# A change to a kernel

A Trainium2 kernel in Tile. Each change is traced through the code before it is run; then its result is given, and at the end why.

## The inputs

From the reference program:

~~~python
D_MODEL = 1024
BATCH = 1
SEQ = 1024
DEPTH = 1
HG_EXPAND = 128
HG_HEADS = D_MODEL // HG_EXPAND
HG_DK = HG_EXPAND
HG_DV = D_MODEL // HG_HEADS
HG_QK = HG_HEADS * HG_DK
HG_WIDTH = HG_HEADS * HG_DV
HG_CHUNK = 64
RET_HEADS = D_MODEL // 256
RET_DK = D_MODEL // RET_HEADS
RET_DV = 2 * RET_DK
RET_QK = RET_HEADS * RET_DK
RET_WIDTH = RET_HEADS * RET_DV
RET_CHUNK = 128
ROPE_BASE = 10000.0
D_FF = 4 * D_MODEL
DEEPNORM_ALPHA = (2 * DEPTH) ** 0.25
DEEPNORM_BETA = (8 * DEPTH) ** -0.25
LN_EPS = 1e-5
HEAD_NORM_EPS = 1e-6
ADA_SCALE = 0.1
IN_SIZES = (HG_QK, HG_QK, HG_WIDTH, HG_WIDTH,
            RET_QK, RET_QK, RET_WIDTH, RET_WIDTH,
            D_MODEL, D_MODEL)
IN_WIDTH = sum(IN_SIZES)
kernel_name = "hgrn2_retention_gated_hybrid_deepnorm_adaln"
_drawn_inputs = setup_inputs
def setup_inputs(seed: int = 0) -> dict:
    key = jax.random.key(seed)
    ks = jax.random.split(key, 20)
    f32 = jnp.float32
    def nrm(k, shape, scale):
        return jax.random.normal(k, shape, f32) * scale
    x = nrm(ks[0], (BATCH, SEQ, D_MODEL), 1.0)
    c = nrm(ks[1], (BATCH, D_MODEL), 1.0)
    positions = jnp.broadcast_to(jnp.arange(SEQ, dtype=jnp.int32), (BATCH, SEQ))
    lb_logits = nrm(ks[2], (DEPTH, HG_QK), 0.5)
    w_ada = nrm(ks[3], (DEPTH, D_MODEL, 6 * D_MODEL), ADA_SCALE * D_MODEL ** -0.5)
    b_ada = nrm(ks[4], (DEPTH, 6 * D_MODEL), 0.01)
    w_in = nrm(ks[5], (DEPTH, D_MODEL, IN_WIDTH), D_MODEL ** -0.5)
    w_pa = nrm(ks[6], (DEPTH, HG_WIDTH, D_MODEL), HG_WIDTH ** -0.5)
    w_pb = nrm(ks[7], (DEPTH, RET_WIDTH, D_MODEL), RET_WIDTH ** -0.5)
    w_o = nrm(ks[8], (DEPTH, D_MODEL, D_MODEL), DEEPNORM_BETA * D_MODEL ** -0.5)
    ln1_g = 1.0 + nrm(ks[9], (DEPTH, D_MODEL), 0.02)
    ln1_b = nrm(ks[10], (DEPTH, D_MODEL), 0.02)
    w_up = nrm(ks[11], (DEPTH, D_MODEL, D_FF), D_MODEL ** -0.5)
    b_up = nrm(ks[12], (DEPTH, D_FF), 0.02)
    w_down = nrm(ks[13], (DEPTH, D_FF, D_MODEL), DEEPNORM_BETA * D_FF ** -0.5)
    b_down = nrm(ks[14], (DEPTH, D_MODEL), 0.02)
    ln2_g = 1.0 + nrm(ks[15], (DEPTH, D_MODEL), 0.02)
    ln2_b = nrm(ks[16], (DEPTH, D_MODEL), 0.02)
    return {"x": x, "c": c, "positions": positions, "lb_logits": lb_logits,
            "w_ada": w_ada, "b_ada": b_ada, "w_in": w_in, "w_pa": w_pa, "w_pb": w_pb,
            "w_o": w_o, "ln1_g": ln1_g, "ln1_b": ln1_b, "w_up": w_up, "b_up": b_up,
            "w_down": w_down, "b_down": b_down, "ln2_g": ln2_g, "ln2_b": ln2_b}
def setup_inputs(seed=0):
    import zlib
    import numpy as np
    out = dict(_drawn_inputs(seed))
    spreads = {}
    factors = {'b_ada': 4.632,
     'ln1_g': 2.721,
     'ln1_b': 2.771,
     'b_up': 4.681,
     'b_down': 18.06,
     'ln2_g': 8.215,
     'ln2_b': 8.181}
    for name, (base, spread) in spreads.items():
        noise = np.random.default_rng([zlib.crc32(name.encode()), seed]).standard_normal(out[name].shape)
        drawn = base * np.exp(spread * noise) if base else spread * noise
        out[name] = __import__('jax').numpy.asarray(drawn.astype(out[name].dtype))
    for name, factor in factors.items():
        out[name] = (out[name] * factor).astype(out[name].dtype)
    return out
~~~

## The kernel

This version passes the check below. Parts that the changes do not touch are left out, as marked.

~~~python
import math
from contextlib import ExitStack
from itertools import chain, islice
import numpy as np
import concourse.bass as bass
import concourse.tile as tile
from concourse import mybir
F32 = mybir.dt.float32
F32R = mybir.dt.float32r
I32 = mybir.dt.int32
U8 = mybir.dt.uint8
AF = mybir.ActivationFunctionType
ALU = mybir.AluOpType
PSUM = bass.MemoryType.PSUM
DRAM = bass.MemoryType.DRAM
P = 128
T = 1024
D = 1024
KT = D // P
HH = 8
RH = 4
DFF = 4 * D
FT = DFF // P
ALPHA = 2.0 ** 0.25
LN_EPS = 1e-5
HEAD_EPS = 1e-6
C_HQ, C_HF, C_HI, C_HG = 0, 1024, 2048, 3072
C_RQ, C_RK, C_RV, C_RG = 4096, 5120, 6144, 8192
C_GA, C_GB = 10240, 11264
B_ADA, B_C, B_G1, B_B1, B_UP, B_LB = 0, 48, 56, 64, 72, 104
N_ROWS = 112
S_SHIFT1, S_SCALE1, S_GATE1, S_SHIFT2, S_SCALE2, S_GATE2 = range(6)
K_ID, K_CAUSAL, K_THETA, K_VSC, K_OSC = 0, 128, 256, 257, 289
N_CONST = 321
DOWN_TAIL = 8
N_LARGE = 14
H_SIZES = (2, 8, 32)
N_MASK = P + 64 + 3 * 384
ADA_WITH = (1, 2)
# ... lines 40 to 46 stand in the diff
ADA_ORDER = [(s, g) for s in (S_GATE2, S_GATE1, S_SCALE2, S_SHIFT2) for g in range(4)]
H_DEFER = ((1, 2), (2, 3))
H_STEPS = 9
def constants():
    c = np.zeros((P, N_CONST), np.float32)
    c[:, K_ID:K_ID + P] = np.eye(P, dtype=np.float32)
    j = np.arange(P)[:, None]
    i = np.arange(P)[None, :]
    c[:, K_CAUSAL:K_CAUSAL + P] = (i >= j).astype(np.float32)
    lin = np.arange(P, dtype=np.float32) * np.float32(1.0 / (P - 1))
    lin[-1] = 1.0
    c[:, K_THETA] = (10000.0 ** (-lin.astype(np.float64))).astype(np.float32)
    lg = np.log1p(-np.exp2(np.float32(-5.0) - np.arange(RH, dtype=np.float32))).astype(np.float32)
    for h in range(RH):
        for n in range(T // P):
            t = n * P + np.arange(P)
            c[:, K_VSC + h * 8 + n] = np.exp(float(lg[h]) * (512 - t)) / 16.0
            c[:, K_OSC + h * 8 + n] = np.exp(float(lg[h]) * (t - 512))
    m = np.zeros((P, N_MASK), np.uint8)
    m[:, :P] = np.eye(P, dtype=np.float32)
    r = np.arange(64)[None, :]
    m[:, P:P + 64] = (j % 2 == 0) & (j // 2 == r)
    for n, s in enumerate(H_SIZES):
        half, quad = j // s % 4, j // (4 * s) == r // (2 * s)
        for i, f in enumerate((r // s % 2 * 2, 1, 0)):
            o = P + 64 + 384 * n + 128 * i
            m[:, o:o + 64] = m[:, o + 64:o + 128] = (half == f) & quad
    return c, m
def weave(a, b, na, nb):
    da = db = False
    ia = ib = 0
    while not (da and db):
        if not da and (db or ia * nb <= ib * na):
            ia += 1
            da = next(a, a) is a
        elif not db:
            ib += 1
            db = next(b, b) is b
def mix(*parts):
    order = sorted((a + (b - a) * (i + 0.5) / n, j) for j, (g, n, a, b) in enumerate(parts) for i in range(n))
    for _, j in order:
        next(parts[j][0], None)
def drain(g):
    for _ in g:
        pass
LINE = 256
# ... lines 93 to 95 left out
    def tile(self, shape, dtype=F32, **kw):
        n, size = math.prod(shape[1:]), 1 if dtype == U8 else 4
        full = -(-n * size // LINE) * LINE // size
        if full == n:
            return self.pool.tile(list(shape), dtype, **kw)
        t = self.pool.tile([shape[0], full], dtype, **kw)[:, :n]
        return t if len(shape) == 2 else t.rearrange("p (a b) -> p a b", a=shape[1])
class Trunk:
# ... lines 104 to 126 left out
    def e2(self, dt=F32):
        return self.xp.tile([P, 512], dt, tag="e", bufs=N_SMALL, name=self.uid("e"))
    def e4(self, dt=F32):
        return self.xp.tile([P, T], dt, tag="fk", bufs=4, name=self.uid("fk"))
# ... lines 131 to 139 left out
    def mm3(self, out, wh, wl, uh, ul, start, stop, more=False):
        mm = self.nc.tensor.matmul
        r = mm(out, wh, uh, start=start, stop=False, skip_group_check=more)
        mm(out, wh, ul, start=False, stop=False, skip_group_check=more)
        return r, mm(out, wl, uh, start=False, stop=stop, skip_group_check=more)
# ... lines 145 to 191 left out
    def specs_R(self, groups, extra):
        V = self.nc.vector
        flat = lambda a: a.rearrange("p (a b) -> p a b", a=4)
        lo, up = slice(0, 512), slice(512, 1024)
# ... lines 196 to 266 left out
    def _split_to(self, n):
        while self.w_split < min(n, len(self.w_tiles)):
# ... lines 269 to 287 left out
            elif place == "R":
                hi, lo = (self.wr.tile([P, 1024], F32R, tag="raw", bufs=4, name=self.uid("wr")) for _ in (0, 1))
            else:
                hi = self.wp.tile([P, 1024], F32R, tag="wh", bufs=3, name=self.uid("wh"))
                lo = self.wp.tile([P, 1024], F32R, tag="wl", bufs=3, name=self.uid("wl"))
# ... lines 293 to 296 left out
    def W(self, key, k=8, ahead=2):
        assert self.w_tiles[self.w_next][1] == key, (self.w_tiles[self.w_next][1], key)
        place = self.w_tiles[self.w_next][2]
        self._split_to(self.w_next + 1 + ahead)
        r = self.w_done.pop(self.w_next)
        self.w_next += 1
        if place in ("raw", "s"):
            return r
        hi, lo = r
        v = (lambda x: x.rearrange("p (k c) -> p k c", k=k))
        return v(hi), v(lo)
    def dense_T(self, wh, wl, half, rhs=None, tag="d"):
        rhs = rhs or self.ublk
        pd = self.ps(tag)
        for k in range(KT):
            uh, ul = rhs(k, half)
            self.mm3(pd, wh[:, k], wl[:, k], uh, ul, k == 0, k == KT - 1)
        return pd
# ... lines 315 to 320 left out
    def combos(self, Bf, tp):
# ... lines 322 to 328 left out
        yield from self.combine("T1", t1)
# ... lines 330 to 336 left out
        yield from self.combine("T2", t2)
        yield from self.combine("T3", t3)
        yield from self.combine("T4", t4)
    def product(self, pd, key, name, cb, first):
        wh, wl = self.W(key + (name,), ahead=4)
        uh, ul = self.cb[cb]
        for k in range(4):
            self.mm3(pd, wh[:, k], wl[:, k], uh[:, k], ul[:, k], first and k == 0, k == 3, more=not first)
    def et(self):
        return self.ev.tile([P, 512], F32, tag="e", bufs=self.e_bufs, name=self.uid("e"))
    def keep(self, src):
        t = self.et()
        self.nc.scalar.activation(t, src, AF.Copy)
        return t
    def seven(self, groups):
# ... lines 352 to 354 left out
        for g, (key, use) in enumerate(groups):
            def put(m, half, bank, kept):
                t = self.et()
                V.tensor_tensor(t, bank, kept, op=ALU.add)
# ... lines 359 to 380 left out
    def seven_rows(self, groups):
        V = self.nc.vector
        def product(banks, key, name, cb, first):
            uh, ul = self.cb[cb]
            for k in range(4):
                while self.w_tiles[self.w_next][1][0] == "ada":
                    self.ada_sum(*self.w_tiles[self.w_next][1][1:])
                wh, wl = (a.rearrange("p a b -> p (a b)") for a in self.W(key + (name, k), ahead=4))
                for tt in range(4):
                    ts = slice(tt * P, tt * P + P)
                    self.mm3(banks[tt], uh[:, k, ts], ul[:, k, ts], wh, wl, first and k == 0, k == 3, more=not first)
        def put(m, half, banks, kept):
            for tt in range(4):
                V.tensor_tensor(kept[tt], kept[tt], banks[tt], op=ALU.add)
                use(m, half, tt, kept[tt], False)
# ... lines 396 to 425 left out
    def use_rows(self, dst, silu):
        def use(m, half, tt, src, bank):
            n = 4 * half + tt
            t = src
            if silu:
                t = self.et()
                self.nc.scalar.activation(t, src, AF.Sigmoid)
                self.nc.vector.tensor_tensor(t, t, src, op=ALU.mult)
            elif bank:
# ... lines 435 to 437 left out
    def consts(self):
# ... lines 439 to 460 left out
        sg = self.small[:, 24:32]
        nc.scalar.activation(sg, c, AF.Sigmoid)
        self.cond = self.small[:, 32:40]
        nc.vector.tensor_tensor(self.cond, c, sg, op=ALU.mult)
# ... lines 465 to 478 left out
    def forget_bound(self):
# ... lines 480 to 484 left out
        self.lb = self.small[:, 56:64]
        nc.vector.tensor_tensor(self.lb, e, e, op=ALU.subtract)
        self.omlb = self.small[:, 64:72]
        nc.vector.tensor_scalar(self.omlb, self.lb, -1.0, 1.0, op0=ALU.mult, op1=ALU.add)
# ... lines 489 to 500 left out
    def start(self):
# ... lines 502 to 512 left out
        for gi, (k0, nk) in enumerate(groups):
# ... lines 514 to 524 left out
            elif gi == 4:
# ... lines 526 to 543 left out
        def turn(k, hf):
# ... lines 545 to 550 left out
            nc.scalar.activation(u, pt, AF.Identity,
                                 scale=self.mod[:, S_SCALE1 * 8 + k:S_SCALE1 * 8 + k + 1],
                                 bias=self.mod[:, S_SHIFT1 * 8 + k:S_SHIFT1 * 8 + k + 1])
# ... lines 554 to 559 left out
        wt = [self.W(("gb", 0, 0), ahead=0), self.W(("gb", 0, 1), ahead=0), self.W(("gb", 1, 0), ahead=0)]
        banks = [[self.ps("d"), self.ps("d")], [self.ps("d"), self.ps("a")], [self.ps("a"), self.ps("b")]]
        ada(1)
        done = 1
        for k in range(KT):
            if done + 1 < len(groups) and where[k][1] == 0 and where[k][0] + 2 > done:
                done += 1
                ada(done)
            for hf in (0, 1):
                if k + 1 < KT:
                    turn(k + 1, hf)
                if k == KT - 1:
                    break
                for (wh, wl), bk in zip(wt, banks):
                    self.mm3(bk[hf], wh[:, k], wl[:, k], *self.ublk(k, hf), k == 0, False)
            if k >= 4 and k < 7:
                next(combos)
        for j, ((wh, wl), bk) in enumerate(zip(wt, banks)):
            for hf in (0, 1):
                self.mm3(bk[hf], wh[:, k], wl[:, k], *self.ublk(k, hf), False, True)
            if j == 0:
                self._split_to(self.w_next + 1)
        self.forget_bound()
        self.tc.keep_in_program_order(nc.sync.dma_start(self.b12_d, Bf["B12"].rearrange("p k t -> p (k t)")))
        return banks, combos
    def start_end(self, banks, combos):
        nc = self.nc
        nc.gpsimd.dma_start(self.mask8, self.i["k_mask"])
        for m in range(4):
            if m == 3:
                wh, wl = self.W(("gb", 1, 1))
                banks.append([])
            for hf in (0, 1):
                if m == 3:
                    banks[3].append(self.dense_T(wh, wl, hf))
                sg = self.wp.tile([P, 512], F32, tag="gate", bufs=2, name=self.uid("gate"))
                nc.scalar.activation(sg, banks[m][hf], AF.Sigmoid)
                nc.gpsimd.dma_start(self.gb_d[m][:, hf * 512:hf * 512 + 512], sg)
        drain(combos)
    def use_gate(self, dst, silu):
        def use(m, half, src, bank):
            nc = self.nc
            t = self.et()
            nc.scalar.activation(t, src, AF.Sigmoid)
            if silu:
# ... lines 605 to 627 stand in the diff
            nc.gpsimd.dma_start(self.f_d[h][:, sl], f)
            nc.gpsimd.dma_start(self.k_d[h][:, sl], t)
        return use
    def use_turned(self, dst):
        kept = {}
        def use(m, half, src, bank):
            if m == 0:
                kept[half] = src
                return
            V = self.nc.vector
            sl = slice(half * 512, half * 512 + 512)
            pe, po = kept[half], src
            cos, sin = self.cos[:, sl], self.sin[:, sl]
            t = [self.et() for _ in range(3)]
            V.tensor_tensor(t[0], pe, cos, op=ALU.mult)
            V.tensor_tensor(t[1], pe, sin, op=ALU.mult)
            V.tensor_tensor(t[2], po, sin, op=ALU.mult)
            V.tensor_tensor(t[0], t[0], t[2], op=ALU.subtract)
            V.tensor_tensor(pe, po, cos, op=ALU.mult)
            V.tensor_tensor(t[1], t[1], pe, op=ALU.add)
            for e in (0, 1):
                self.nc.gpsimd.dma_start(dst[e * P:(e + 1) * P, sl], t[e])
        return use
    def reload(self):
        t = self.ut(F32)
# ... lines 653 to 662 stand in the diff
                yield from self.h_dense(p)
    def h_load(self, p, hd):
        nc = self.nc
        h = 2 * p + hd
        s = self.hst.setdefault(p, [dict(), dict()])[hd]
        s["q"], s["f"], s["k"] = self.hq[hd], self.e4(), self.e4()
# ... lines 669 to 698 stand in the diff
            s["v"] = v
        c0 = p % 2 * 256
        self.nc.sync.dma_start(v, self.hi_d[p // 2][:, c0:c0 + 256].rearrange("(t p) c -> p t c", p=P))
    def h_levels(self, p, hd):
        nc = self.nc
        h = 2 * p + hd
        s = self.hst[p][hd]
        q, f, k = s["q"], s["f"], s["k"]
        S = [self.hS[(2 * h + hf) % len(self.hS)] for hf in (0, 1)]
        V = nc.vector
        fv = f.rearrange("p (b two) -> p two b", two=2)
        V.tensor_tensor(q[:, 2], q[:, 1], fv[:, 1], op=ALU.mult)
        yield
        for bk in range(4):
            pa = self.ps("a", (P, 384)).rearrange("p (c b w) -> p c b w", c=2, w=3)
            for c in (0, 1):
                n = 2 * bk + c
                nc.tensor.matmul(pa[:, c].rearrange("p b w -> p w b"), k[:, n * P:(n + 1) * P], q[:, :, n * 64:(n + 1) * 64], start=True, stop=True)
            Sv = S[bk // 2][:, bk % 2 * 2:bk % 2 * 2 + 2, :].rearrange("p c (b two) -> p c b two", two=2)
            mk = self.mask8[:, :P].rearrange("p (b two) -> p b two", two=2).unsqueeze(1).to_broadcast([P, 2, 64, 2])
            V.copy_predicated(Sv, mk, pa[:, :, :, 0:2])
            V.copy_predicated(Sv[:, :, :, 1], self.mask8[:, P:P + 64].unsqueeze(1).to_broadcast([P, 2, 64]), pa[:, :, :, 2])
            if bk == 1:
                yield
        X = self.hX
        qp = X[:, 0]
        V.tensor_tensor(qp.rearrange("p (b two) -> p two b", two=2), q[:, 0::2],
                        fv[:, 0].unsqueeze(1).to_broadcast([P, 2, T // 2]), op=ALU.mult)
        ke = k.rearrange("p (b two) -> p two b", two=2)[:, 0]
        V.tensor_tensor(ke, ke, fv[:, 1], op=ALU.mult)
        Dt = self.hD[hd]
        V.tensor_tensor(Dt, fv[:, 0], fv[:, 1], op=ALU.mult)
        for ln, sz in enumerate(H_SIZES):
            B = T // (4 * sz)
            Xv = X.rearrange("p w (b f s) -> p w f b s", f=4, s=sz)
            kv = k.rearrange("p (b f s) -> p f b s", f=4, s=sz)
            Dv = Dt.rearrange("p (b f) -> p f b", f=4)
            D2 = self.xp.tile([P, 2 * B], F32, tag=f"D{2 * ln + 1}", bufs=1, name=self.uid("D"))
            last = sz == H_SIZES[-1]
            D4 = self.xp.tile([P, B], F32, tag=f"D{2 * ln + 2}", bufs=2 if last else 1, name=self.uid("D"))
            by = lambda d, *sh: (d if len(sh) == 2 else d.unsqueeze(1).to_broadcast([P, 2, B])).unsqueeze(len(sh)).to_broadcast([P, *sh])
            V.tensor_tensor(Xv[:, 1, 2], Xv[:, 0, 3], by(Dv[:, 2], B, sz), op=ALU.mult)
            V.tensor_tensor(Xv[:, 1, 1::2], Xv[:, :, 2], by(Dv[:, 1], 2, B, sz), op=ALU.mult)
            D2v = D2.rearrange("p (b two) -> p two b", two=2)
            V.tensor_tensor(D2v, Dv[:, 0::2], Dv[:, 1::2], op=ALU.mult)
            V.tensor_tensor(D4, D2v[:, 0], D2v[:, 1], op=ALU.mult)
            yield
            for bk in range(4):
                pa = self.ps("a", (P, 384))
                for c in (0, 1):
                    n = 2 * bk + c
                    mv = X[:, :, n * P:(n + 1) * P].rearrange("p w (b r) -> p b w r", r=4 * sz)[:, :, :, sz:]
                    nc.tensor.matmul(pa[:, c * 192:(c + 1) * 192].rearrange("p (b w r) -> p b w r", w=2, r=3 * sz),
# ... lines 752 to 758 stand in the diff
                        nc.scalar.activation(Sv[r0:r0 + 32, :, dst], qv[r0:r0 + 32, :, src], AF.Copy)
                    if bk == 1:
                        yield
                    continue
                for j, (dst, src) in enumerate(((Sv[:, :, 1::2], pv[:, :, 0, 0::2]), (Sv[:, :, 2:4], pv[:, :, :, 1]),
                                                (Sv[:, :, 2:4], pv[:, :, 1, 0::2]))):
                    o = P + 64 + 384 * ln + 128 * j
                    V.copy_predicated(dst, self.mask8[:, o:o + 128].rearrange("p (b two s) -> p b two s", two=2, s=sz), src)
                if bk == 1:
                    yield
            V.tensor_tensor(kv[:, 0::2], kv[:, 0::2], Dv[:, 1::2].unsqueeze(3).to_broadcast([P, 2, B, sz]), op=ALU.mult)
            V.tensor_tensor(kv[:, 0:2], kv[:, 0:2], by(D2v[:, 1], 2, B, sz), op=ALU.mult)
            if last:
                Q = s["Q"] = [self.e2() for _ in (0, 1)]
                for hf in (0, 1):
                    bs = slice(hf * B // 2, hf * B // 2 + B // 2)
                    Qv = Q[hf].rearrange("p (b f s) -> p f b s", f=4, s=sz)
                    nc.scalar.activation(Qv[:, 0], Xv[:, 0, 0, bs], AF.Copy)
                    V.tensor_tensor(Qv[:, 1], Xv[:, 0, 1, bs], by(Dv[:, 0, bs], B // 2, sz), op=ALU.mult)
                    V.tensor_tensor(Qv[:, 2:4], Xv[:, :, 2, bs], D2v[:, 0, bs].unsqueeze(1).to_broadcast([P, 2, B // 2]).unsqueeze(3).to_broadcast([P, 2, B // 2, sz]), op=ALU.mult)
            else:
                V.tensor_tensor(Xv[:, 0, 1], Xv[:, 0, 1], by(Dv[:, 0], B, sz), op=ALU.mult)
                V.tensor_tensor(Xv[:, 0, 2:4], Xv[:, :, 2], by(D2v[:, 0], 2, B, sz), op=ALU.mult)
            Dt = D4
        s["S"], s["D"] = S, Dt
        yield
    def h_states(self, p, hd):
        nc = self.nc
        h = 2 * p + hd
        s = self.hst[p][hd]
        k, v, Q, S, Dt = s["k"], s["v"], s["Q"], s["S"], s["D"]
        def turned(hf):
            g = self.e2()
            nc.sync.dma_start(g, self.hg_d[h][:, hf * 512:hf * 512 + 512])
            pb = self.ps("b")
            for c in range(4):
                cs = slice(hf * 512 + c * P, hf * 512 + c * P + P)
                nc.tensor.transpose(pb[:, c * P:(c + 1) * P], k[:, cs], self.ident)
            kt = self.e2()
            nc.scalar.activation(kt, pb, AF.Copy)
            return g, kt
        state = None
        nxt = turned(0)
        yield
        for hf in (0, 1):
            g, kt = nxt
            ob, sq = (self.e2().rearrange("p (c e) -> p c e", c=4) for _ in (0, 1))
            ms = self.xp.tile([P, 4], F32, tag="ms", bufs=2, name=self.uid("ms"))
            for c in range(4):
                n = 4 * hf + c
                vn = v[:, n, hd * P:(hd + 1) * P]
# ... lines 810 to 812 left out
                nc.tensor.matmul(po, S[hf][:, c, :], vn, start=n == 0, stop=True)
                nc.scalar.activation(ob[:, c, :], po, AF.Copy)
                nc.scalar.activation(sq[:, c, :], ob[:, c, :], AF.Square, accum_out=ms[:, c:c + 1])
                if n < 7:
                    pu = self.ps("c", (P, P))
                    nc.tensor.matmul(pu, kt[:, c * P:(c + 1) * P], vn, start=True, stop=True)
                    ns = self.xp.tile([P, P], F32, tag="st", bufs=2, name=self.uid("st"))
                    if n == 0:
                        nc.vector.tensor_copy(ns, pu)
                    else:
                        nc.vector.scalar_tensor_tensor(ns, state, Dt[:, n:n + 1], pu, op0=ALU.mult, op1=ALU.add)
                    state = ns
                if n == 2:
                    nxt = turned(1)
                if c == 3:
                    nc.vector.tensor_scalar(ms, ms, 1.0 / P, HEAD_EPS, op0=ALU.mult, op1=ALU.add)
                    rs = self.xp.tile([P, 4], F32, tag="rs", bufs=2, name=self.uid("rs"))
                    nc.gpsimd.tensor_tensor(rs, ms, self.mhalf[:, :4], op=ALU.pow)
                    self.later(H_DEFER[h // 7][0], lambda ob=ob, rs=rs, hf=hf, g=g: self.h_scale(h, hf, ob, rs, g))
                yield
    def h_scale(self, h, hf, ob, rs, g):
        for c in range(4):
            r = self.nc.scalar.activation(ob[:, c, :], ob[:, c, :], AF.Copy, scale=rs[:, c:c + 1])
            if c == 0:
                self.tc.keep_in_program_order(r)
        self.later(H_DEFER[h // 7][1], lambda: self.h_out(h, hf, ob, g))
    def h_out(self, h, hf, ob, g):
        nc = self.nc
        pb = self.ps("b")
        for c in range(4):
            r = nc.tensor.transpose(pb[:, c * P:(c + 1) * P], ob[:, c, :], self.ident)
            if c == 0:
                self.tc.keep_in_program_order(r)
        ot = self.e2()
        nc.vector.tensor_tensor(ot, pb, g, op=ALU.mult)
        nc.gpsimd.dma_start(self.oh_d[h][:, hf * 512:hf * 512 + 512], ot)
    def h_stream(self):
        states = iter(())
        for h in range(HH + 1):
            p, hd = divmod(h, 2)
            levels = self.h_levels(p, hd) if h < HH else iter(())
            if hd == 1 and p < 3:
                self.h_values(p + 1)
# ... lines 856 to 862 stand in the diff
            assert next(levels, None) is None
            if h < HH:
                states = self.h_states(p, hd)
        while self.pend:
            self.tick()
            yield
    def gate_proj(self, what, dst, ms):
        nc = self.nc
        for m in ms:
            wh, wl = self.W((what, m // 2, m % 2))
            for hf in (0, 1):
                pd = self.dense_T(wh, wl, hf)
                sg = self.e2()
                nc.scalar.activation(sg, pd, AF.Sigmoid)
                nc.gpsimd.dma_start(dst[m][:, hf * 512:hf * 512 + 512], sg)
                yield
    def h_merge(self):
        nc = self.nc
        o = []
        for e in range(KT):
            t = self.wr.tile([P, 1024], F32, tag="raw", bufs=4, name=self.uid("ohr"))
            nc.sync.dma_start(t, self.oh_d[e])
            o.append(self.ut(k=2))
            self.split(o[e][:, 0], o[e][:, 1], t)
        yield
        rhs = lambda k, half: (o[k][:, 0, half * 512:half * 512 + 512], o[k][:, 1, half * 512:half * 512 + 512])
        for m in range(KT):
            wh, wl = self.W(("pa", m // 2, m % 2))
            for hf in (0, 1):
                sl = slice(hf * 512, hf * 512 + 512)
                sg = self.e2()
                nc.sync.dma_start(sg, self.ga_d[m][:, sl])
                pd = self.dense_T(wh, wl, hf, rhs)
                nc.vector.tensor_tensor(sg, pd, sg, op=ALU.mult)
                nc.gpsimd.dma_start(self.y1_d[m][:, sl], sg)
                yield
    def rotary(self):
        nc = self.nc
        V = nc.vector
        MAG = 12582912.0
        TWO_PI = 2.0 * math.pi
        def parts(v, bits):
            out = []
# ... lines 906 to 918 left out
        W = 256
# ... lines 920 to 924 left out
        for s in range(T // W):
            cs = slice(s * W, (s + 1) * W)
            pi = self.rp.tile([P, W], I32, tag="rot_i", bufs=1, name=self.uid("rot"))
            nc.sync.dma_start(pi, self.i["positions"][0:1, cs].to_broadcast([P, W]))
            a, m, y, n = (self.rp.tile([P, W], F32, tag="rot_" + c, bufs=1, name=self.uid("rot")) for c in "amyn")
# ... lines 930 to 943 left out
            nc.scalar.activation(y, a, AF.Sin, scale=0.5)
# ... lines 945 to 947 left out
    def r_qk(self, h):
# ... lines 949 to 952 left out
        for hf in (0, 1):
            sl = slice(hf * 512, hf * 512 + 512)
            q, k = ([self.e2() for _ in (0, 1)] for _ in (0, 1))
            for t, d in ((q, self.rq_d), (k, self.rk_d)):
                for e in (0, 1):
                    nc.sync.dma_start(t[e], d[h][e * P:(e + 1) * P, sl])
# ... lines 959 to 975 left out
    def r_scores(self, h, q, k):
# ... lines 977 to 979 left out
        for c in range(4):
            cs = slice(c * P, (c + 1) * P)
# ... lines 982 to 986 left out
        sf = self.e2().rearrange("p (c i) -> p c i", c=4)
        nc.vector.tensor_tensor(sf, pa.rearrange("p (c i) -> p c i", c=4),
                                self.cst[:, K_CAUSAL:K_CAUSAL + P].unsqueeze(1).to_broadcast([P, 4, P]), op=ALU.mult)
        sh, sl = (self.e2(F32R).rearrange("p (c i) -> p c i", c=4) for _ in (0, 1))
        self.split(sh, sl, sf)
        self.rst[h].setdefault("s", []).append((sh, sl))
# ... lines 993 to 995 left out
    def r_v(self, h, n):
        nc = self.nc
        hi, lo = self.e2(F32R), self.e2(F32R)
# ... lines 999 to 1001 left out
        nc.scalar.activation(hi, t, AF.Copy, scale=sc)
        nc.vector.scalar_tensor_tensor(lo, t, sc, hi.bitcast(F32), op0=ALU.mult, op1=ALU.subtract)
        return hi, lo
    def r_head(self, h, banks="ccb"):
# ... lines 1006 to 1015 left out
        for n in range(8):
            g = self.e2()
# ... lines 1018 to 1022 left out
            cs = slice(c * P, (c + 1) * P)
            ns = None
            if n < 7:
                kh, kl = st["kn"][n // 2]
                ns = []
                for e in (0, 1):
                    es = slice(e * P, (e + 1) * P)
                    for i, (l, r) in enumerate(((kh, vh), (kl, vh), (kh, vl))):
                        mm(G[e], l[:, n % 2, es], r, start=n == 0 and i == 0, stop=i == 2, skip_group_check=n > 0)
                    gg = self.e4(F32R)
# ... lines 1033 to 1036 left out
            sh, sl = st["s"][hf]
            pairs = [(sh[:, c, :], vh), (sl[:, c, :], vh), (sh[:, c, :], vl)]
# ... lines 1039 to 1046 left out
            nc.scalar.activation(of[n], po, AF.Copy, scale=self.cst[:, K_OSC + h * 8 + n:K_OSC + h * 8 + n + 1])
# ... lines 1048 to 1050 left out
    def r_heads(self):
        for h in range(2, RH):
            yield from self.r_head(h)
# ... lines 1054 to 1056 left out
    def r_fill(self):
        yield from self.h_merge()
        self.os = [self.r_merge_in(1, e) for e in range(4)]
    def r_norm(self, h, n, of, g):
# ... lines 1061 to 1068 left out
        nc.scalar.activation(of, of, AF.Copy, scale=rs)
        self.later(3, lambda: self.r_out(h, n, of))
    def r_out(self, h, n, of):
# ... lines 1072 to 1075 left out
        ot = self.e2().rearrange("p (e t) -> p e t", e=4)
        nc.scalar.activation(ot, pb.rearrange("p (e t) -> p e t", e=4), AF.Copy)
        nc.gpsimd.dma_start(self.or_d[h].rearrange("(e p) t -> p e t", p=P)[:, :, n * P:(n + 1) * P], ot)
    def ada_sum(self, sec, g):
        raws = self.W(("ada", sec, g), ahead=4)
        acc = self.e2()[:, :256] if self.ap is None else self.ap.tile([P, 256], F32, tag="adacc", bufs=4, name=self.uid("acc"))
# ... lines 1082 to 1084 left out
    def ada_sums(self):
        pr = None
        for n, (acc, sec, g) in enumerate(self.acc):
            if n % 2 == 0:
                pr = self.ps("a")
            pn = pr[:, n % 2 * 256:n % 2 * 256 + 256]
# ... lines 1091 to 1095 left out
    def ada_row(self, acc, sec, g, pr):
        nc = self.nc
        nc.tensor.matmul(pr, self.ones, acc, start=True, stop=True)
        br = (self.et() if self.ap else self.e2())[:1, :256]
        nc.sync.dma_start(br, self.i["b_ada"][0:1, sec * D + 256 * g:sec * D + 256 * g + 256])
        nc.vector.scalar_tensor_tensor(br, pr, 1.0, br, op0=ALU.add, op1=ALU.add)
# ... lines 1102 to 1108 left out
    def r_merge_acc(self, h, mp, os, halves, key, ahead):
        nc, V = self.nc, self.nc.vector
        wh, wl = self.W(key, k=4, ahead=ahead)
        for j in (0, 1):
            m = 2 * mp + j
            ms = slice(j * P, (j + 1) * P)
            for hf in halves:
                sl = slice(hf * 512, hf * 512 + 512)
                if h == RH - 1:
                    gb = self.e2()
                    nc.sync.dma_start(gb, self.gb_d[m][:, sl])
                    y1 = self.e2()
                    nc.sync.dma_start(y1, self.y1_d[m][:, sl])
                pd = self.ps("d")
                for e in range(4):
                    self.mm3(pd, wh[:, e, ms], wl[:, e, ms], os[e][0][:, sl], os[e][1][:, sl], e == 0, e == 3)
                if h == 0:
                    t = self.e2()
                    nc.scalar.activation(t, pd, AF.Copy)
# ... lines 1128 to 1131 left out
                V.tensor_tensor(ya, ya, pd, op=ALU.add)
# ... lines 1133 to 1135 left out
    def r_first(self):
        os = [self.r_merge_in(0, e) for e in range(4)]
        for mp in range(4):
            yield from self.r_merge_acc(0, mp, os, (0, 1), ("pb", 0, mp, 0), 2)
# ... lines 1140 to 1150 left out
    def out_proj(self):
# ... lines 1152 to 1161 left out
        def coefs():
            AB = op.tile([P, 16], F32, name="u2AB")
            A, B = AB[:, 0:8], AB[:, 8:16]
# ... lines 1165 to 1170 left out
            for j in range(2):
                js = slice(j * 512, j * 512 + 512)
# ... lines 1173 to 1179 left out
        def y_parts(t):
            yh = self.wp.tile([P, 8, P], F32R, tag="wh", bufs=3, name=self.uid("yh"))
            yl = self.wp.tile([P, 8, P], F32R, tag="wl", bufs=3, name=self.uid("yl"))
            for q in (0, 1):
                ks = slice(4 * q, 4 * q + 4)
# ... lines 1185 to 1187 left out
        for t in range(8):
# ... lines 1189 to 1194 left out
            for ch in (0, 1):
                cs = slice(ch * 512, ch * 512 + 512)
# ... lines 1197 to 1205 left out
            nc.scalar.activation(z, z, AF.Identity, scale=rs, bias=nm)
# ... lines 1207 to 1216 left out
    def out_second(self, t, z, A, B, RA, RB):
        nc, V = self.nc, self.nc.vector
        hf, tl = t // 4, t % 4
        ts = slice(tl * P, (tl + 1) * P)
# ... lines 1221 to 1223 left out
        for q in (0, 1):
# ... lines 1225 to 1227 left out
            for k in range(4):
                kk = 4 * q + k
                nc.scalar.activation(self.u2f[f"B{q + 1}{hf + 1}"][:, k, ts], pt[:, k * P:(k + 1) * P], AF.Identity,
                                     scale=A[:, kk:kk + 1], bias=B[:, kk:kk + 1])
# ... lines 1232 to 1237 left out
        elif t > 3:
            next(self.u2, None)
    def second_parts(self, hf):
        for q in (0, 1):
            b = f"B{q + 1}{hf + 1}"
            yield from self.combine(b, self.u2f[b])
    def keep_h(self, j, name, t):
        self.nc.gpsimd.dma_start(self.h_d[j][name], t)
    def use_square(self, j, tile, last):
        V = self.nc.vector
        h = {}
        def use(m, half, src, bank):
# ... lines 1250 to 1252 left out
            nc.scalar.activation(t, src, AF.Relu, bias=self.cols[:, B_UP + i:B_UP + i + 1])
# ... lines 1254 to 1262 left out
            elif name == "L22":
# ... lines 1264 to 1276 left out
    def up_plain(self):
        wt = [self.W(("up", 0, t)) for t in (0, 1)]
        use = self.use_square(0, self.rt, (1, 1))
        for half in (0, 1):
            for m in (0, 1):
                use(m, half, self.dense_T(*wt[m], half), True)
    def down_seven(self):
# ... lines 1284 to 1300 left out
        def prepare(n):
# ... lines 1302 to 1305 left out
            if p == 0 and s < 4:
                raws[j] = self.W(("dn", s, j))
# ... lines 1308 to 1311 left out
            elif right == "R11":
                src = r[0][:, 0]
            elif right == "T1":
                src = self.t1 = tmp()
                V.tensor_tensor(src, r[0][:, 512:], r[0][:, :512], op=ALU.subtract)
            elif right == "T2":
                src = T2[j]
                V.tensor_tensor(src, r[1], self.t1, op=ALU.subtract)
            elif right == "R22":
                src = r[0][:, 512:]
                V.tensor_tensor(T2[j], r[0][:, :512], T2[j], op=ALU.subtract)
            elif right == "T3":
# ... lines 1324 to 1331 left out
        def multiply(n, tts, last):
# ... lines 1333 to 1335 left out
            for tt in tts:
                ts = slice(tt * P, tt * P + P)
# ... lines 1338 to 1341 left out
        lo, up = slice(0, 512), slice(512, 1024)
# ... lines 1343 to 1350 left out
        def second_part(t):
            mv, rs = self.norm_stats(stats[:, t])
            for cs in (lo, up):
                z = rows[t][:, cs]
                V.scalar_tensor_tensor(z, z, mv[:, 0:1], consts["lg"][:, cs], op0=ALU.subtract, op1=ALU.mult)
                V.scalar_tensor_tensor(z, z, rs, consts["lb"][:, cs], op0=ALU.mult, op1=ALU.add)
# ... lines 1357 to 1367 left out
        for n, (s, j, p) in enumerate(seq):
            if n + AHEAD < len(seq):
                prepare(n + AHEAD)
            if n == 4:
                for name, ap in (("g2", self.g_d[S_GATE2]), ("lg", i["ln2_g"]), ("lb", i["ln2_b"])):
# ... lines 1373 to 1386 left out
            for tt in range(4):
# ... lines 1388 to 1390 left out
                elif (s, p) == (0, 1):
                    add(X, tt, lo)
                    later.append(lambda tt=tt: first_part(tt, lo))
                elif (s, p) == (1, 0):
                    keep(Y, 4 + tt, up)
                elif (s, p) == (1, 1):
                    keep(X, tt, up)
                elif s == 2:
                    add(X, 4 + tt, up)
                    later.append(lambda tt=tt: first_part(4 + tt, up))
                elif s == 3:
                    add(Y, tt, up)
                    later.append(lambda tt=tt: first_part(tt, up))
            if s == 3:
                later += [lambda tt=tt: second_part(tt) for tt in range(4)]
def build(ctx, tc, ins, out):
    k = Trunk(ctx, tc, ins, out)
    k.pool("edge", "right").pool.tile([P, 24], F32, name="edge")
    k.up = k.pool("u", "left")
    k.cp = k.pool("const", "left")
    k.wr = k.pool("raw", "left")
    k.psum = k.pool("psum", space=PSUM)
    k.dp = k.pool("dram", space=DRAM)
    dt = lambda name, n, rows=P: [k.dp.tile([rows, T], F32, name=f"{name}{j}") for j in range(n)]
    k.oh_d, k.hg_d = dt("oh_d", HH), dt("hg_d", HH)
    k.v_d, k.rg_d = ([k.dp.tile([T, 512], F32, name=f"{c}_d{h}") for h in range(RH)] for c in ("v", "rg"))
    k.hi_d = [k.dp.tile([T, 512], F32, name=f"hi_d{h}") for h in (0, 1)]
    k.or_d = dt("or_d", RH, 512)
    k.q_d, k.f_d, k.k_d = dt("q_d", HH), dt("f_d", HH), dt("k_d", HH)
    k.rq_d, k.rk_d = dt("rq_d", RH, 256), dt("rk_d", RH, 256)
    k.ga_d, k.gb_d, k.y1_d = dt("ga_d", KT), dt("gb_d", KT), dt("y1_d", KT)
    k.h_d = [{c: k.dp.tile([P, 512], F32, name=f"h_d{j}{c}") for c in ("L11", "L12", "L22", "S1", "S2", "S3", "S4")}
             for j in range(FT // 2)]
    k.yb_d = [[k.dp.tile([P, 2048], F32, name=f"yb_d{a}{b}") for b in (0, 1)] for a in (0, 1)]
    k.b12_d = k.dp.tile([P, 2048], F32, name="b12_d")
    k.z2_d = [k.dp.tile([P, D], F32, name=f"z2_d{t}") for t in range(8)]
    k.g_d = {s: k.dp.tile([1, D], F32, name=f"g_d{s}") for s in (S_GATE1, S_GATE2)}
    w_in = ins["w_in"]
    light = []
    for j in range(4):
        light.append((("hg", j), C_HG + 256 * j, k.use_gate(lambda m, j=j: k.hg_d[2 * j + m], True)))
        light.append((("ga", j), C_GA + 256 * j, k.use_gate(lambda m, j=j: k.ga_d[2 * j + m], False)))
    kept = light[:3]
    del light[:3]
    for h in range(RH):
        kept.append((("rq", h), C_RQ + 256 * h, k.use_turned(k.rq_d[h])))
        if h < RH - 1:
# ... lines 1438 to 1444 stand in the diff
    for p in (p for p in range(4) if p not in H_SEVEN):
        plain.append(k.in_turn(*(k.spec_T(w_in, 0, c0 + 256 * p, (c, p)) for c, c0 in (("hq", C_HQ), ("hf", C_HF)))))
    ada = []
    for s, g in ADA_ORDER:
        c0 = s * D + 256 * g
        pcs = [ins["w_ada"][512 * i:512 * i + 512, c0:c0 + 256].rearrange("(k p) c -> p k c", p=P) for i in (0, 1)]
        ada.append((pcs, [(("ada", s, g), "raw", None)]))
    for h in range(RH):
        if h == 1:
            for m in range(4):
                plain.append(k.spec_T(ins["w_pa"], 0, 256 * m, ("pa", m)))
        for hv in (0, 1) if h == RH - 1 else (0,):
            for mp in range(4):
                w = ins["w_pb"][512 * h:512 * h + 512, 256 * mp:256 * mp + 256].rearrange("(k p) c -> p k c", p=P)
                plain.append(k.spec_1(w, ("pb", h, mp, hv)))
                if h in ADA_WITH and mp % 2 == 1:
                    plain.append(ada.pop())
                if h == RH - 1:
                    kk = 4 * hv + mp
                    plain.append(k.spec_1(ins["w_o"][kk * P:(kk + 1) * P, :], ("wo", kk), "R" if kk == 6 else "w" if kk == 7 else "U"))
    plain.append(k.spec_T(ins["w_up"], 0, 0, ("up", 0)))
    ups = [(("up", j), k.use_square(j, k.rt, (1, 0))) for j in range(1, 16)]
    rest = k.specs_S([(ins["w_up"], 256 * key[1], key, False) for key, _ in ups])
    wd = ins["w_down"]
    two = lambda j, cs: wd[256 * j:256 * j + 256, cs].rearrange("(k p) c -> p k c", p=P)
    lo, up = slice(0, 512), slice(512, 1024)
    for st in range(4):
        for j in range(FT // 2):
            pcs = {0: [two(j, lo)],
                   1: [wd[256 * j:256 * j + P, :], wd[256 * j + P:256 * j + 256, up]],
                   2: [two(j, up)],
                   3: [wd[256 * j + P:256 * j + 256, :]]}[st]
            rest.append((pcs, [(("dn", st, j), "raw", None)]))
    rows = [(("hi", 0), k.use_rows(k.hi_d, False))]
    rows += [(("rv", g), k.use_rows(k.v_d[2 * g:2 * g + 2], False)) for g in (0, 1)]
    rows += [(("rg", g), k.use_rows(k.rg_d[2 * g:2 * g + 2], True)) for g in (0, 1)]
    sevens = k.specs_R([(w_in, {"hi": C_HI, "rv": C_RV, "rg": C_RG}[key[0]] + 1024 * key[1], key) for key, _ in rows],
                       [(ADA_AT[j], spec) for j, spec in enumerate(ada)])
    sevens += k.specs_S([(w_in, c0, key, key[0] in ("rq", "rk")) for key, c0, _ in kept])
    k.build_stream([first, sevens, plain, rest], {("gb", 2, 0): 1})
    with ExitStack() as sb:
        with ExitStack() as sx:
            k.wp = k.pool("w0", "left", sx)
# ... lines 1488 to 1493 left out
        with ExitStack() as se:
# ... lines 1495 to 1505 left out
            weave(k.seven([(key, use) for key, _, use in kept]), turns, 12, 2)
    k.hst, k.rst = {}, {}
# ... lines 1508 to 1510 left out
    with ExitStack() as s:
# ... lines 1512 to 1522 left out
        hq = [k.up.tile([P, 2048], F32, tag="U", bufs=N_LARGE, name=f"hq{j}") for j in (0, 1)]
        k.hq = [t[:, :1536].rearrange("p (w b) -> p w b", w=3) for t in hq]
        k.hD = [t[:, 1536:] for t in hq]
        k.hv = [k.ut(F32, 8) for _ in (0, 1)]
        for hd in (0, 1):
            k.h_load(0, hd)
            if hd == 0:
# ... lines 1530 to 1534 left out
        nf, n = 8 * (4 - len(H_SEVEN)), 9 * H_STEPS
        mix((rec, n - 4, 4, n), (k.h_fill(), nf, 4, H_FILL), (pb, 16, H_FILL, PB_END), (r1, R1_N, R1_AT, n))
# ... lines 1537 to 1544 left out
        for h in range(1, RH):
            os, k.os = k.os, []
            for hv in ((0,), (1,)) if h == RH - 1 else ((0, 1),):
                for mp in range(4):
# ... lines 1549 to 1555 left out
                    if h == RH - 1:
                        k.wo.append(k.W(("wo", 4 * hv[0] + mp), k=1, ahead=0 if final else 2))
# ... lines 1558 to 1587 left out
def kernel(**inputs):
    import concourse.bacc as bacc
    from concourse.bass_utils import run_bass_kernel_spmd
# ... lines 1591 to 1610 left out
~~~

## The check

Each version is built for the chip and then run in the instruction-level simulator with its race detector on. The run must end, and the outputs must be finite and agree with the reference within bounds. A version can fail by a data race, a semaphore race, a deadlock, NaN or inf, wrong values, a read of memory that it has not written, or a refusal by the build. The simulator fills memory that was never written with NaN and refuses most reads of bytes that still belong to an earlier tile. Tile gives a tile its slot at its first write; tiles of one tag take their slots in the order in which the code first writes them, while other ready work may be reordered; a deadlock over slots is found when the kernel is built. The race detector takes semaphore waits and drains, with what follows from them, as order. Queue order serves between TensorE's matmuls and transposes, except in the row-tile case below; on another engine it does not order a compute instruction's write after an earlier compute instruction's read, whatever the distance. It also counts as data races, when nothing orders them, two engines on one PSUM bank and 32-partition quadrant, reads included; two matmuls from different row tiles of one tiling mode into one bank and quadrant; and two Pool instructions in which different Q7 cores both read or both write the same 16 partitions, the cores being counted from each operand's start partition. A wait on an engine's compute instruction covers its earlier compute instructions. Most reads of SBUF or PSUM bytes last written under another tensor's name are refused, padding included.

## Change 1, to the kernel above

~~~diff
--- before.py
+++ after.py
@@ -40,7 +40,7 @@
 ADA_AT = (3, 5, 7, 9, 20, 22, 24, 26, 40, 43, 58, 61)
 ROT_AT = (13, 17, 21)
 N_SMALL = 15
-H_SEVEN = (0,)
+H_SEVEN = (0, 1)
 GB_N, H_LOAD = 5, 5
 H_FILL = 63
 PB_END, R1_N, R1_AT = 85, 3, 72
@@ -605,23 +605,23 @@
                 nc.vector.tensor_tensor(t, t, src, op=ALU.mult)
             nc.gpsimd.dma_start(dst(m)[:, half * 512:half * 512 + 512], t)
         return use
-    def use_query(self, p):
+    def use_query(self, p, tile):
         def use(m, half, src, bank):
             nc = self.nc
             h = 2 * p + m
-            sg, t = self.et(), self.et()
+            sg, t = tile(), tile()
             nc.scalar.activation(sg, src, AF.Sigmoid)
             pr, sr = (a.rearrange("p (b two) -> p two b", two=2) for a in (src, sg))
             tv = t.rearrange("p (two b) -> p two b", two=2)
             nc.vector.scalar_tensor_tensor(tv, pr, self.omlb[:, h:h + 1], sr, op0=ALU.mult, op1=ALU.mult)
             nc.gpsimd.dma_start(self.q_d[h].rearrange("p (w b) -> p w b", w=2)[:, :, half * 256:half * 256 + 256], tv)
         return use
-    def use_forget(self, p):
+    def use_forget(self, p, tile):
         def use(m, half, src, bank):
             nc = self.nc
             h = 2 * p + m
             sl = slice(half * 512, half * 512 + 512)
-            f, t = self.et(), self.et()
+            f, t = tile(), tile()
             nc.scalar.activation(f, src, AF.Sigmoid)
             nc.scalar.activation(t, src, AF.Sigmoid, scale=-1.0)
             nc.scalar.activation(f, f, AF.Identity, scale=self.omlb[:, h:h + 1], bias=self.lb[:, h:h + 1])
@@ -653,10 +653,13 @@
         self.nc.sync.dma_start(t.rearrange("p k t -> p (k t)"), self.b12_d)
         yield from self.combine("B12", t)
     def h_dense(self, p):
-        self.hst.setdefault(p, [dict(), dict()])
+        uses = {"hq": self.use_query(p, self.e2), "hf": self.use_forget(p, self.e2)}
         for hd in (0, 1):
             for what in ("hq", "hf"):
-                yield from self.h_cols(p, what, hd)
+                wh, wl = self.W((what, p, hd))
+                for hf in (0, 1):
+                    uses[what](hd, hf, self.dense_T(wh, wl, hf), True)
+                    yield
     def h_fill(self):
         for p in range(4):
             if p not in H_SEVEN:
@@ -669,30 +672,6 @@
         nc.sync.dma_start(s["q"][:, 0:2], self.q_d[h].rearrange("p (w b) -> p w b", w=2))
         nc.sync.dma_start(s["f"], self.f_d[h])
         nc.sync.dma_start(s["k"], self.k_d[h])
-    def h_cols(self, p, what, hd):
-        nc = self.nc
-        h = 2 * p + hd
-        s = self.hst[p][hd]
-        wh, wl = self.W((what, p, hd))
-        if what == "hq":
-            s["q"] = self.hq[hd]
-        elif what == "hf":
-            s["f"], s["k"] = self.e4(), self.e4()
-        for hf in (0, 1):
-            sl = slice(hf * 512, hf * 512 + 512)
-            pd = self.dense_T(wh, wl, hf)
-            if what == "hf":
-                nc.scalar.activation(s["f"][:, sl], pd, AF.Sigmoid)
-                nc.scalar.activation(s["k"][:, sl], pd, AF.Sigmoid, scale=-1.0)
-                nc.scalar.activation(s["f"][:, sl], s["f"][:, sl], AF.Identity,
-                                     scale=self.omlb[:, h:h + 1], bias=self.lb[:, h:h + 1])
-            else:
-                sg = self.e2()
-                nc.scalar.activation(sg, pd, AF.Sigmoid)
-                pr, sr = (a.rearrange("p (b two) -> p two b", two=2) for a in (pd, sg))
-                nc.vector.scalar_tensor_tensor(s["q"][:, 0:2, hf * 256:hf * 256 + 256], pr, self.omlb[:, h:h + 1], sr,
-                                               op0=ALU.mult, op1=ALU.mult)
-            yield
     def h_values(self, p):
         v = self.hv[p % 2]
         for s in self.hst.setdefault(p, [dict(), dict()]):
@@ -752,7 +731,7 @@
                                      k[:, n * P:(n + 1) * P], mv, start=True, stop=True)
                 pv = pa.rearrange("p (b w r s) -> p b w r s", w=2, r=3, s=sz)
                 Sv = S[bk // 2][:, bk % 2 * 2:bk % 2 * 2 + 2, :].rearrange("p c (b f s) -> p (c b) f s", f=4, s=sz)
-                if sz == 32 and p == 3:
+                if sz == 32:
                     qv = pv.rearrange("p b w r s -> p b (w r) s")
                     for r0, dst, src in ((0, slice(1, 2), slice(0, 1)), (64, slice(3, 4), slice(2, 3)), (32, slice(2, 4), slice(1, 5, 3)),
                                          (0, slice(2, 4), slice(3, 6, 2))):
@@ -856,7 +835,7 @@
             for n in range(H_STEPS):
                 next(states, None)
                 next(levels, None)
-                if n == H_LOAD and h > 0 and (h + 1) // 2 in H_SEVEN:
+                if n == H_LOAD and 0 < h < HH - 1:
                     self.h_load((h + 1) // 2, (h + 1) % 2)
                 self.tick()
                 yield
@@ -1438,7 +1417,7 @@
             kept.append(light.pop(0))
         kept.append((("rk", h), C_RK + 256 * h, k.use_turned(k.rk_d[h])))
     for p in H_SEVEN:
-        kept += [(("hq", p), C_HQ + 256 * p, k.use_query(p)), (("hf", p), C_HF + 256 * p, k.use_forget(p))]
+        kept += [(("hq", p), C_HQ + 256 * p, k.use_query(p, k.et)), (("hf", p), C_HF + 256 * p, k.use_forget(p, k.et))]
     kept += light
     first = [k.spec_T(w_in, 0, C_GB + 256 * m, ("gb", m)) for m in (0, 1)]
     plain = [k.spec_T(w_in, 0, C_GB + 256 * m, ("gb", m), ("U" if m == 2 else "w", "w")) for m in (2, 3)]
~~~

### Trace

1. The hunks in order.
 - `H_SEVEN` becomes `(0, 1)`. Head pair 1 is now made by `seven`, and pairs 2 and 3 by `h_fill`.
 - `use_query` and `use_forget` take a tile maker and still write DRAM `q_d`, `f_d`, `k_d`.
 - `h_dense` allocates from tag "e" through `self.e2`, uses banks of tag "d", and writes DRAM instead of the SBUF tiles `hq` and "fk".
 - `h_cols` is removed.
 - In `h_levels` the size-32 ScalarE copies into `S` serve every pair, where they served only pair 3.
 - `h_stream` calls `h_load` for `0 < h < HH - 1`.
 - `kept` passes `k.et`.

2. Stream order. `plain` now holds `in_turn` specs for pairs 2 and 3 only, and `kept` holds hq/hf for 0 and 1. `W` asserts the key. `h_dense` asks ("hq",p,0), ("hf",p,0), ("hq",p,1), ("hf",p,1), the sequence `h_cols` asked. `seven` gets its keys and uses from the same list `kept`. Each removed `h_cols` call is matched by one `self.W`, so the key order holds.

3. New operands. `use_query` views a [P,512] PSUM bank and an e2 tile as pairs of columns, and `tv` as two halves of 256. VectorE reads one PSUM tensor (`pr`) and one SBUF tensor (`sr`). `use_forget` has ScalarE read PSUM and write SBUF. The `nc.gpsimd.dma_start` calls move SBUF to DRAM. None of these is illegal by the Trainium skill's PSUM page, which allows one PSUM tensor input per VectorE instruction. `q_d[h]` viewed as w=2 by 512 receives columns `half*256` to `+256` in each w, so both halves together fill it.

4. Size-32 copies. Does ScalarE write what the masks selected? For s=32, `quad` is always true (j//128 = 0, r//64 = 0). Mask 0 takes rows 0-31 into block 1 and rows 64-95 into block 3, from w0 r0 and r2; the copies use src 0 and src 2. Mask 1 takes rows 32-63 into blocks 2, 3 from w0r1, w1r1, which are indices 1 and 4, matching `slice(1,5,3)`. Mask 2 takes rows 0-31 into blocks 2, 3 from w1r0, w1r2, which are 3 and 5, matching `slice(3,6,2)`. The same cells receive the same values for every pair. Start partitions 0, 32, 64 are quadrant starts.

5. "fk" slots, bufs=4. `h_load` for head h+1 runs in iteration h at n=5 and takes two slots. Live are f,k of head h, and k of head h-1 until `turned(1)`. `h_states` of head h-1 gives its first yield at n=0, then c=0,1,2 at n=1,2,3; `if n == 2: nxt = turned(1)` falls at n=3. The last read of the older k is thus written before the load at n=5. f of h-1 was last read in `h_levels`. The two older slots free up with no cycle.

6. `hq` reuse. Head h+1 loads into `self.hq[(h+1)%2]`, the tile of head h-1, whose `q` is last read in `h_levels(h-1)`, finished an iteration earlier. `hD` is columns 1536 and up, and the load fills `q[:, 0:2]`, columns 0-1023. Tile's tracking of these accesses orders the DMA behind them.

7. Who writes `q_d`, `f_d`, `k_d` before each load? Pairs 0 and 1 come from `seven`, run before `h_stream` is built. Pairs 2 and 3 come from `h_fill`, interleaved by `mix`. Tile derives dependencies from the order in which accesses are traced, so the writes must be traced before the load.

8. The times in `mix`. `nf = 8 * (4 - 2) = 16`, `n = 81`. Fill item i is at 4 + 59(i+0.5)/16. The stream entry `(rec, n - 4, 4, n)` has 77 items in 77 units, so item i is at 4.5+i. If four steps of `rec` have already run, global step g is at g+0.5. The left-out lines 1530-1534 hold that start. Both `n - 4` and start 4 point to four earlier steps, and `H_FILL = 63` equals 7*9, the first levels step of head 7, where the earlier version needed its fill complete.

9. Which item makes what? One pair is eight items: hq hd0 (2), hf hd0 (2), hq hd1 (2), hf hd1 (2). Each `next` runs the code up to its own yield.
 - Head 4: complete at item 3, time 16.9; load in h=3, g=32, time 32.5. Written first.
 - Head 5: item 7, time 31.7; load g=41, time 41.5. Written first.
 - Head 6: item 11, time 46.4; load g=50, time 50.5. Written first.
 - Head 7: hq at items 12 and 13 (50.1, 53.8), hf half 0 at item 14 (57.5), hf half 1 at item 15 (61.2). The load is in h=6 at n=5, g = 6*9+5 = 59, time 59.5.

10. Head 7 is out of order. At 59.5 `h_load(3, 1)` traces `dma_start(s["f"], self.f_d[h])` and the same for `k_d[h]`, both over all 1024 columns. Columns 512-1023 of `f_d[7]` and `k_d[7]` are written only by item 15, at 61.2. Nothing earlier writes those columns: the `h < 4` heads use other tensors `f_d0` to `f_d3`. The later store becomes a write after this read and cannot feed it.

11. Could unseen lines rescue this? If `rec` had run no steps beforehand, g=59 would be item 59 at 63.5, after the fill. That would leave the -4 and start at 4 unexplained. `h_stream` has no yield before its inner loop, so its step numbering is firm.

12. Remaining: "e" slots. `use_forget` takes two of the 15, released by its stores; `use_query` likewise takes two. Nothing in `h_dense` holds an "e" slot across a yield, so no circular wait appears.

13. Weighing. Steps 2 to 6 and 12 close. Step 10 is fixed by trace order and holds on every schedule, given the four initial steps. The load reads half of `f_d[7]` and `k_d[7]` before any write. The first failure should be that read of unwritten DRAM; if the copy is let through, NaN would follow in head 7. The forecast is an unwritten read, with NaN as the nearest alternative.

Verdict before the run: it reads memory that it has not written, or goes out of bounds (chance of passing: 10 in 100).

### Result

The version produced NaN or inf.

~~~text
NonfiniteError: f_d7_118 has 65536 nan elements, 50%
~~~

## Trying a fix

Steps 9 and 10 found this fault. `f_d7` is `self.f_d[7]`, and its 65536 NaN elements, 50%, are the 128 by 512 half that fill item 15 stores at 61.2, after the load at 59.5. The same move must cover `k_d[7]`. `H_LOAD` can move it without moving the `pb` entry.

~~~diff
--- before.py
+++ after.py
@@ -42,5 +42,5 @@
 N_SMALL = 15
 H_SEVEN = (0, 1)
-GB_N, H_LOAD = 5, 5
+GB_N, H_LOAD = 5, 8
 H_FILL = 63
 PB_END, R1_N, R1_AT = 85, 3, 72
~~~

Head 7 now loads at global step 6*9+8 = 62, time 62.5, behind the last fill item at 61.2 and ahead of its levels at 63.5. Heads 4 to 6 gain margin. By n=8 the older "fk" tiles have had their last reads traced, so slot pressure does not grow. Head pairs 2 and 3 keep their DRAM path. The remaining risk is a second fault that the NaN hid. Chance of passing: 83 in 100.

The patched version passed the check.

The run confirms that a load traced after the last store finds both halves; the patched version was not run on a chip. The patch cures the fault and keeps the whole change. It gives up lead: head 7's load now comes one step before its levels instead of four, and the loads of heads 2 to 6 move equally late. Lowering `H_FILL` to 60 would also put item 15 ahead of the old load, at 58.25, untried.

## Why change 1 failed

A load from DRAM must be traced after every store whose data it needs, because Tile takes its dependencies from the order of the trace and a store traced later counts as a write after the read. The rule comes from the code and from how Tile tracks accesses.

Before the change, `h_cols` wrote pair 3 straight into its SBUF tiles, so `H_FILL = 63` had to beat only head 7's first levels step. The DRAM round trip moved that deadline to the load. A chip would be harmed too, since the load could fetch old DRAM bytes for half of `f_d[7]` and half of `k_d[7]`.

The trace in hindsight. The cause was reached, in steps 9 and 10. The reported outcome was NaN, which step 13 gave only as the nearest alternative.

Step 13 names the right read and is wrong only in the kind of failure that it put first: the run reported the unwritten half of the DRAM tile as NaN, not as an unwritten read.

Steps 8 and 11 rested on left-out lines for the four earlier `rec` steps. The 50% settles that doubt: exactly one of the two halves was stored, so the load fell between items 14 and 15, and a load at 63.5 would have found both. The patched version's pass agrees with those times. Step 2 also rests on the unprinted body of `in_turn`.

To carry over. When a producer that wrote SBUF directly is changed to store to DRAM for a later prefetch, recompute the interleave against the step that issues the load, not the step that first uses the data. Check the last piece of the last head.
